# A change to a kernel

A Trainium2 kernel in Tile. Each change is traced through the code before it is run; then its result is given, and at the end why.

## The inputs

From the reference program:

~~~python
D_MODEL = 1024
BATCH = 1
SEQ = 512
DEPTH = 1
CHUNK = 64
EPS = 1e-6
D_A = D_MODEL
CONV_A = 3
D_B = D_MODEL
LRU_HEADS = 16
LRU_BW = D_B // LRU_HEADS
CONV_B = 4
LRU_C = 8.0
D_C = D_MODEL
RWKV_HEAD = 64
RWKV_HEADS = D_C // RWKV_HEAD
R_W = 64
R_A = 64
R_V = 32
R_G = 128
LNX_EPS = RWKV_HEAD * 1e-5
D_FF = 4 * D_MODEL
N_BRANCH = 3
COLS_A = 3 * D_A
COLS_B = 2 * D_B
COLS_GATE = N_BRANCH * D_MODEL
COLS_C = 3 * D_C + R_W + R_A + R_G
N_IN = COLS_A + COLS_B + COLS_GATE + COLS_C
DEPTH_2 = 2
GRID_W = 64
Q_BLOCK = 128
ROPE_THETA = 10000.0
MLA_HEADS = 8
MLA_Q_LORA = 512
MLA_KV_LORA = 256
MLA_NOPE = 64
MLA_ROPE = 32
MLA_V = 64
GQA_Q_HEADS = 8
GQA_KV_HEADS = 2
GQA_HEAD_DIM = 64
DIFF_HEADS = 8
DIFF_QK = 64
DIFF_V = 2 * DIFF_QK
REL_BUCKETS = 32
REL_MAX_DIST = 128
MOE_GROUPS = 4
MOE_EXPERTS_PER_GROUP = 8
MOE_EXPERTS = MOE_GROUPS * MOE_EXPERTS_PER_GROUP
MOE_TOP_K = 2
MOE_HIDDEN = 512
MOE_BLOCK = 128
AB_IN = sum(AB_SPLITS)
C_OUT = DIFF_HEADS * DIFF_V
def setup_inputs(seed=0):
    out = dict(first_inputs(seed))
    for name, value in second_inputs(seed + 1).items():
        if name != "x":
            out[name + "_2"] = value
    return out
def setup_inputs(seed=0):
    import zlib
    import numpy as np
    out = dict(_drawn_inputs(seed))
    spreads = {}
    factors = {'merge_b': 8.0,
     'lru_conv_b': 5.93,
     'lru_ba': 8.0,
     'lru_bi': 8.0,
     'rwkv_w2': 8.0,
     'rwkv_a0': 3.889,
     'rwkv_a2': 3.914,
     'rwkv_kk': 3.74,
     'rwkv_ka': 3.554,
     'rwkv_lnx_g': 3.142,
     'rwkv_lnx_b': 8.0,
     'norm_mix_2': 8.0,
     'norm_ffn_2': 4.076,
     'ab_q_a_norm_2': 8.0,
     'ab_w_qb_2': 3.135,
     'ab_kv_a_norm_2': 8.0,
     'ab_mla_qn_2': 8.0,
     'ab_mla_kn_2': 8.0,
     'ab_gqa_qn_2': 8.0,
     'ab_gqa_kn_2': 8.0,
     'c_qn_2': 8.0,
     'c_kn_2': 8.0,
     'c_lam_q1_2': 6.641,
     'c_lam_k1_2': 3.791,
     'c_lam_q2_2': 5.016,
     'c_lam_k2_2': 200.0,
     'c_subln_2': 8.0,
     'moe_b_group_2': 5.707,
     'moe_b_expert_2': 7.805}
    for name, (base, spread) in spreads.items():
        noise = np.random.default_rng([zlib.crc32(name.encode()), seed]).standard_normal(out[name].shape)
        drawn = base * np.exp(spread * noise) if base else spread * noise
        out[name] = __import__('jax').numpy.asarray(drawn.astype(out[name].dtype))
    for name, factor in factors.items():
        out[name] = (out[name] * factor).astype(out[name].dtype)
    return out
~~~

## The kernel

This version passes the check below. Parts that the changes do not touch are left out, as marked.

~~~python
import math
from contextlib import ExitStack
import numpy as np
import concourse.bass as bass
import concourse.tile as tile
from concourse import mybir
F32 = mybir.dt.float32
F32R = mybir.dt.float32r
I32 = mybir.dt.int32
AF = mybir.ActivationFunctionType
ALU = mybir.AluOpType
AX = mybir.AxisListType
PSUM = bass.MemoryType.PSUM
DRAM = bass.MemoryType.DRAM
P = 128
T = 512
# ... lines 17 to 22 stand in the diff
_VECS = ["norm1_g", "merge_ba", "merge_bb", "merge_bc", "ca0", "ca1", "ca2", "cb0", "cb1", "cb2", "cb3",
         "lru_conv_b", "lru_ba", "lru_bi", "lru_a_param", "mu_r", "mu_k", "mu_v", "rwkv_w0", "rwkv_a0",
         "rwkv_kk", "rwkv_ka", "rwkv_rk", "rwkv_lnx_g", "rwkv_lnx_b", "norm2_g"]
VI = {n: i for i, n in enumerate(_VECS)}
def _chan(v):
# ... lines 28 to 34 left out
def lay_out_first(i):
    g = lambda n: np.asarray(i[n])
    vec = {n: g(n)[0] for n in ["norm1_g", "lru_conv_b", "lru_ba", "lru_bi", "lru_a_param", "rwkv_w0", "rwkv_a0",
                                "rwkv_kk", "rwkv_ka", "rwkv_lnx_g", "rwkv_lnx_b", "norm2_g"]}
# ... lines 39 to 51 left out
    for j in range(NJ):
        for o in (base, base + D, base + 2 * D, D, 2 * D, 0, 3 * D, 4 * D, 5 * D, 6 * D, 7 * D):
            order.append(np.arange(o + j * P, o + (j + 1) * P))
    win = np.stack([np.ascontiguousarray(w_in[:, o]).reshape(NJ, P, P).transpose(1, 0, 2).reshape(P, D) for o in order])
    bd = []
    for n in ("lru_wa", "lru_wi"):
# ... lines 58 to 62 left out
        bd.append(b)
    return dict(
        x=np.ascontiguousarray(g("x")[0]), pv=pv, mul=mul, win=win,
        lru_w=np.ascontiguousarray(np.stack(bd, axis=1)),
        w2a2=np.ascontiguousarray(np.concatenate([g("rwkv_w2")[0], g("rwkv_a2")[0]], axis=0)),
# ... lines 68 to 73 left out
def shape_constants():
# ... lines 75 to 78 left out
    s, t = np.meshgrid(np.arange(L), np.arange(L), indexing="ij")
    m = np.concatenate([(s < t), (s <= t)], axis=1).astype(np.float32)
    mask = np.tile(m, (4, 1))
    reset = np.zeros((P, NCH, L + 1), np.float32)
# ... lines 83 to 86 left out
def split3(nc, hi, lo, full, eng_lo=None):
    nc.scalar.activation(hi, full, AF.Copy)
    (eng_lo or nc.vector).tensor_tensor(lo, full, hi.bitcast(F32), op=ALU.subtract)
# ... lines 90 to 93 left out
def row_squares(nc, K, ss, x, b, half, eng=None, junk=None):
    if eng is not None:
# ... lines 96 to 98 left out
    nc.scalar.activation(K.junk, x[:, b, half * T:(half + 1) * T], AF.Square, accum_out=ss[:, b, half:half + 1])
def inv_rms(nc, K, ss, b, n=D, eps=1e-6, scale=None):
    v = K.small.tile([P, 1], F32, tag="nv", name="nv", bufs=4)
    nc.vector.tensor_tensor(v, ss[:, b, 0:1], ss[:, b, 1:2], op=ALU.add)
    if scale is not None:
        nc.vector.tensor_scalar(v, v, scale, scale, op0=ALU.mult, op1=ALU.mult)
    nc.vector.tensor_scalar(v, v, 1.0 / n, eps, op0=ALU.mult, op1=ALU.add)
    r = K.small.tile([P, 1], F32, tag="nr", name="nr", bufs=8)
    nc.gpsimd.tensor_tensor(r, v, K.mhalf, op=ALU.pow)
    return r
def sums(K, name):
    return K.small.tile([P, 4, 2], F32, tag="ss" + name, name="ss" + name)
def weights(nc, K, src):
    raw = K.wp.tile([P, D], F32, tag="raw", name="raw", bufs=3)
    nc.sync.dma_start(raw, src)
# ... lines 114 to 122 left out
def channels(nc, K, ps, xn, gain, shift=None):
    for k in range(NJ):
        pt = to_channels(nc, K, ps, xn, k)
        if shift is None:
            nc.scalar.activation(K.hh[:, k], pt, AF.Copy, scale=gain(k))
            nc.vector.scalar_tensor_tensor(K.hl[:, k], pt, gain(k), K.hh[:, k].bitcast(F32), op0=ALU.mult, op1=ALU.subtract)
        else:
            nc.scalar.activation(K.hh[:, k], pt, AF.Identity, scale=gain(k), bias=shift(k))
            t = K.tmp.tile([P, T], F32, tag="lo", name="lo")
            nc.vector.scalar_tensor_tensor(t, pt, gain(k), K.hh[:, k].bitcast(F32), op0=ALU.mult, op1=ALU.subtract)
            nc.gpsimd.tensor_scalar(K.hl[:, k], t, 1.0, shift(k), op0=ALU.mult, op1=ALU.add)
def first_block(tc, K, d, stage=9, dbg=None):
# ... lines 135 to 138 left out
    pool2 = lambda name, bufs=1, **k: es2.enter_context(tc.tile_pool(name=name, bufs=bufs, **k))
    cst = pool2("cst1")
    ps = pool2("ps1", 3, space=PSUM)
    psx = pool2("psx1", 2, space=PSUM)
    psc = pool2("psc1", 1, space=PSUM)
    drp = pool2("drp", 2, space=DRAM)
    def load(shape, src, name, pl=cst, eng=nc.sync):
        t = pl.tile(shape, F32, name=name)
        eng.dma_start(t, src)
# ... lines 148 to 150 left out
    V = lambda n, j: pv[:, VI[n] * NJ + j: VI[n] * NJ + j + 1]
# ... lines 152 to 154 left out
    mask = load([P, 2 * L], d["mask"], "mask", eng=nc.scalar)
    reset = load([P, NCH * (L + 1)], d["reset"], "reset", eng=nc.scalar)
# ... lines 157 to 169 left out
    tp = pool2("tp", 2)
    der = {}
    def derive(name, *a, src, **k):
        t = cst.tile([P, NJ], F32, name="d_" + name)
        nc.vector.tensor_scalar(t, VV(src), *a, **k)
# ... lines 175 to 180 stand in the diff
    oml = cst.tile([P, 2], F32, name="oml")
    nc.vector.tensor_scalar(oml, mul, -1.0, 1.0, op0=ALU.mult, op1=ALU.add)
    sp = cst.tile([P, NJ], F32, name="sp")
    s_e = cst.tile([P, NJ], F32, name="s_e")
    s_y = cst.tile([P, NJ], F32, name="s_y")
# ... lines 186 to 204 left out
    nc.vector.memset(ecn, -EC / 16)
    ecp = cst.tile([P, 1], F32, name="ecp")
    nc.vector.memset(ecp, EC / 16)
    blk2 = cst.tile([P, 2], F32, name="blk2")
    nc.gpsimd.tensor_copy(blk2, blk[:, 0:P:64])
    blk2m = cst.tile([P, 2], F32, name="blk2m")
    nc.vector.tensor_scalar(blk2m, blk2, 1.0 / 64, None, op0=ALU.mult)
    cen = cst.tile([P, P], F32, name="cen")
    nc.vector.scalar_tensor_tensor(cen, blk, -1.0 / 64, ident, op0=ALU.mult, op1=ALU.add)
    def dense(idx, name):
        wh, wl = weights(nc, K, d["win"][idx])
        wh, wl = (t.rearrange("p (k f) -> p k f", f=P) for t in (wh, wl))
        o = ps.tile([P, T], F32, tag="mm", name="d_" + name)
        for k in range(NJ):
            mm3(nc, o, wh[:, k], wl[:, k], hh[:, k], hl[:, k], k == 0, k == NJ - 1)
        return o
    def shift(out, src, mu, om):
        nc.scalar.activation(out, src, AF.Copy, scale=om)
        nc.vector.scalar_tensor_tensor(out[:, 1:], src[:, :T - 1], mu, out[:, 1:], op0=ALU.mult, op1=ALU.add)
    xwa = cst.tile([P, T], F32, name="xwa")
    o = dense(0, "xwa")
    shift(xwa, o, mul[:, 0:1], oml[:, 0:1])
    nc.scalar.activation(xwa[:64], xwa[:64], AF.Tanh)
    xg = cst.tile([P, T], F32, name="xg")
    o = dense(1, "xg")
    shift(xg, o, mul[:, 1:2], oml[:, 1:2])
    nc.scalar.activation(xg, xg, AF.Tanh, scale=0.5)
    nc.vector.tensor_scalar(xg, xg, 0.5, 0.5, op0=ALU.mult, op1=ALU.add)
    NB = 2
    vz = [cst.tile([P, NCH, NB, 64], F32, name=f"vz{i}") for i in range(2)]
    psr = psc.tile([P, 2, NB, 64], F32, name="psr")
    nc.vector.memset(psr, 0.0)
    mt = {}
    m_t = {}
    def wtile(name, n=T):
        return tp.tile([P, n], F32, tag="t", name=name, bufs=K.nt)
    def wpart(src, name):
# ... lines 242 to 312 stand in the diff
        nc.vector.tensor_tensor(bv, bo, vs, op=ALU.mult)
        MT = rk.tile([P, NCH, 2 * L], F32, tag="MT", name="MT")
        BK = rk.tile([P, NCH, 64], F32, tag="BK", name="BK")
        for hb in range(2):
            pm = psx.tile([P, 8, 2 * L], F32, tag="x", name="pm")
            for c8 in range(8):
                c = hb * 8 + c8
                for h in range(2):
                    q = slice(64 * h, 64 * h + 64)
                    nc.tensor.matmul(pm[q, c8], bk[q, c].rearrange("p a l -> p (a l)"),
                                     ar[q, c].rearrange("p a l -> p (a l)"), start=True, stop=True,
                                     tile_position=(64 * h, 64 * h))
            nc.vector.tensor_tensor(MT[:, hb * 8:hb * 8 + 8], pm, mask.unsqueeze(1).to_broadcast([P, 8, 2 * L]), op=ALU.mult)
# ... lines 326 to 331 stand in the diff
                c = hb * 8 + c8
                for h in range(2):
                    q = slice(64 * h, 64 * h + 64)
# ... lines 335 to 340 stand in the diff
                c = hb * 8 + c8
                for h in range(2):
                    q = slice(64 * h, 64 * h + 64)
                    o = slice(64 * h + 32, 64 * h + 64)
                    nc.tensor.matmul(pb[o, c8], vs[q, c * L:(c + 1) * L], cen[q, q], start=True, stop=True,
                                     tile_position=(64 * h, 64 * h + 32))
# ... lines 347 to 352 stand in the diff
            for h in range(2):
                q = slice(64 * h, 64 * h + 64)
# ... lines 355 to 360 stand in the diff
                c = hb * 8 + c8
                for h in range(2):
                    o = slice(64 * h, 64 * h + 32)
                    o2 = slice(64 * h + 32, 64 * h + 64)
                    nc.tensor.matmul(pb[o, c8], MT[o2, c, 0:L], st["vz"][o2, c, jj], start=True, stop=True,
                                     tile_position=(64 * h + 32, 64 * h))
            for h in range(2):
                o = slice(64 * h, 64 * h + 32)
                nc.scalar.activation(st["vz"][o, hb * 8:hb * 8 + 8, jj], pb[o], AF.Copy)
        st["AM"].append(AM)
        st["ar"].append(ar)
        st["MT"].append(MT)
        st["BK"].append(BK)
        st["bv"].append(bv)
    def solve(st):
        n = NB * 2 * NCH
        at = tp.tile([n, L, L], F32, tag="at", name="at", bufs=1)
        xt = tp.tile([n, L, L], F32, tag="xt", name="xt", bufs=1)
        tm = tp.tile([n, L * L // 4 + 16], F32, tag="tm", name="tm", bufs=1)
        nc.sync.dma_start(at, st["ad"].rearrange("j h c s t -> (j h c) s t"))
        nc.gpsimd.memset(xt, 0.0)
        nc.gpsimd.memset(xt.rearrange("p s t -> p (s t)")[:, 0:L * L:L + 1], 1.0)
        for t in range(L - 1, 0, -1):
            w = L - t
            m = tm[:, :t * w].rearrange("p (s c) -> p s c", c=w)
            nc.vector.tensor_tensor(m, at[:, 0:t, t:t + 1].to_broadcast([n, t, w]),
                                    xt[:, t:t + 1, t:].to_broadcast([n, t, w]), op=ALU.mult)
            nc.vector.tensor_tensor(xt[:, 0:t, t:], xt[:, 0:t, t:], m, op=ALU.add)
        nc.sync.dma_start(st["td"].rearrange("j h c s t -> (j h c) s t"), xt)
        for jj in range(NB):
            TT = rk.tile([P, NCH, L], F32, tag="TT", name="TT", bufs=2)
            for h in range(2):
                for i in range(2):
                    nc.sync.dma_start(TT[64 * h + L * i:64 * h + L * i + L], st["td"][jj, h].rearrange("c s t -> s c t"))
# ... lines 395 to 400 stand in the diff
            for c in range(NCH):
                for h in range(2):
                    q = slice(64 * h, 64 * h + 64)
                    o = slice(64 * h + 32 * (c % 2), 64 * h + 32 * (c % 2) + 32)
# ... lines 405 to 410 stand in the diff
                    c = hb * 8 + c8
                    for h in range(2):
                        o = slice(64 * h, 64 * h + 32)
                        nc.tensor.matmul(pt[o, c8], TT[o, c], st["vz"][o, c, jj], start=True, stop=True, tile_position=(64 * h, 64 * h))
                for h in range(2):
                    o = slice(64 * h, 64 * h + 32)
                    nc.scalar.activation(st["vz"][o, hb * 8:hb * 8 + 8, jj], pt[o], AF.Copy)
    def chain(st):
        Vz = st["vz"]
        u0 = None
        ys = [psx.tile([P, T], F32, tag="y", name="y") for _ in range(NB)]
        heads = [(jj, h, slice(64 * h, 64 * h + 64)) for jj in range(NB) for h in range(2)]
        for c in range(NCH):
            uv = Vz[:, c]
            if c:
                for jj, h, q in heads:
                    nc.tensor.matmul(psr[64 * h:64 * h + 32, 0, jj], st["MT"][jj][q, c, 0:L], u0[q, jj], start=True, stop=True,
                                     tile_position=(64 * h, 64 * h))
                uv = tp.tile([P, NB, 64], F32, tag="uv", name="uv")
                nc.vector.tensor_tensor(uv, psr[:, 0], Vz[:, c], op=ALU.add)
            if c < NCH - 1:
                for jj, h, q in heads:
                    nc.tensor.matmul(psr[q, 1, jj], st["BK"][jj][q, c], uv[q, jj], start=True, stop=True,
                                     tile_position=(64 * h, 64 * h))
                un = tp.tile([P, NB, 64], F32, tag="un", name="un")
                wl = st["wl"][:, :, c:c + 1].to_broadcast([P, NB, 64])
                if c:
                    nc.vector.tensor_tensor(un, psr[:, 1], u0, op=ALU.add)
                    nc.vector.tensor_tensor(un, un, wl, op=ALU.mult)
                else:
                    nc.vector.tensor_tensor(un, psr[:, 1], wl, op=ALU.mult)
            for jj, h, q in heads:
                oo = ys[jj][q, c * L:(c + 1) * L]
                if c:
                    nc.tensor.matmul(oo, u0[q, jj], st["ar"][jj][q, c, 1], start=True, stop=False, tile_position=(64 * h, 64 * h))
# ... lines 446 to 469 stand in the diff
        return t
    def abg(j):
        i0 = 2 + 11 * j + 3
# ... lines 473 to 488 stand in the diff
        nc.scalar.activation(xb[:, 3:], o, AF.Copy)
        u = wtile("u")
        nc.gpsimd.tensor_scalar(u, xb[:, 3:], V("cb3", j), V("lru_conv_b", j), op0=ALU.mult, op1=ALU.add)
        for t in range(3):
            nc.vector.scalar_tensor_tensor(u, xb[:, t:t + T], V(f"cb{t}", j), u, op0=ALU.mult, op1=ALU.add)
        lru_w = tp.tile([P, 2, P], F32, tag="lruw", name="lruw")
        nc.scalar.dma_start(lru_w, d["lru_w"][:, :, j])
        ga = psx.tile([P, T], F32, tag="x", name="ga")
        nc.tensor.matmul(ga, lru_w[:, 0], u, start=True, stop=True)
        tg = wtile("tg")
        nc.scalar.activation(tg, ga, AF.Tanh, scale=0.5, bias=DV("hlru_ba", j))
        gi = psx.tile([P, T], F32, tag="x", name="gi")
        nc.tensor.matmul(gi, lru_w[:, 1], u, start=True, stop=True)
        ti = wtile("ti")
        nc.scalar.activation(ti, gi, AF.Tanh, scale=0.5, bias=DV("hlru_bi", j))
        nc.vector.scalar_tensor_tensor(u, ti, 1.0, u, op0=ALU.add, op1=ALU.mult)
        aa = wtile("aa")
        nc.scalar.activation(aa, tg, AF.Exp, scale=sp4n[:, j:j + 1], bias=sp4n[:, j:j + 1])
        for _ in range(3):
            nc.scalar.activation(aa, aa, AF.Square)
        nc.scalar.activation(tg, tg, AF.Tanh, scale=sp4[:, j:j + 1], bias=sp4[:, j:j + 1])
        nc.scalar.activation(ti, aa, AF.Square)
        nc.vector.scalar_tensor_tensor(tg, ti, 1.0, tg, op0=ALU.add, op1=ALU.mult)
        nc.scalar.activation(tg, tg, AF.Sqrt, scale=0.0625)
        nc.vector.memset(tg[:, 0:1], 0.25)
# ... lines 514 to 519 stand in the diff
        nc.gpsimd.tensor_scalar(g2_, g2_, math.sqrt(2 / math.pi) * 0.044715, math.sqrt(2 / math.pi), op0=ALU.mult, op1=ALU.add)
        nc.vector.tensor_tensor(g2_, g2_, o, op=ALU.mult)
# ... lines 522 to 563 stand in the diff
    for j in range(NJ):
        nc.scalar.activation(hh[:, j], m_t[j], AF.Copy, scale=0.5)
        nc.vector.scalar_tensor_tensor(hl[:, j], m_t[j], 0.5, hh[:, j].bitcast(F32), op0=ALU.mult, op1=ALU.subtract)
    es2.close()
    x = K.x = K.es.enter_context(tc.tile_pool(name="xp", bufs=1, reuse_waits="tile")).tile([P, 4, D], F32, name="x")
    K.tmp = K.es.enter_context(tc.tile_pool(name="tmp", bufs=2, reuse_waits="tile"))
    K.es_gm = ExitStack()
# ... lines 571 to 582 left out
    nc.scalar.dma_start(fg, d["final_g"].unsqueeze(0).to_broadcast([P, D]))
# ... lines 584 to 586 left out
    def tick():
        n_tick[0] += 1
        for _ in range(1 + n_tick[0] % 2):
            next(side, None)
    def rows_product(w, n, lhs, first_row=0, accs=(psa, psa), done=None):
        for half in range(2):
            acc = [accs[half].tile([P, T], F32, tag="acc" if accs[half] is psa else "mm", name="acc") for _ in range(4)]
# ... lines 594 to 616 left out
    if stage == 2:
        nc.sync.dma_start(dbg["xo"].rearrange("(b p) f -> p b f", p=P), x)
# ... lines 619 to 636 left out
    def final(b, half):
# ... lines 638 to 641 left out
        if half:
            r1 = inv_rms(nc, K, s1, b)
            r2 = inv_rms(nc, K, s2, b, scale=r1)
            nc.vector.tensor_scalar(xn[:, b], xn[:, b], r1, r2, op0=ALU.mult, op1=ALU.mult)
            K.r1.append(r1)
    K.r1 = []
# ... lines 648 to 651 left out
    for g in range(4):
        nxt = up(g + 1) if g < 3 else None
        if g == 3:
            for _ in side:
# ... lines 656 to 658 left out
    if stage == 3:
        nc.sync.dma_start(dbg["xo"].rearrange("(b p) f -> p b f", p=P), x)
# ... lines 661 to 673 left out
def second_constants():
    t = np.arange(T)
    mc, ms = _rope(t, 32)
    rc, rs = _rope(t // 64, 32)
    cc, cs = _rope(t % 64, 32)
    return dict(rope_m=np.ascontiguousarray(np.stack([_tok(mc), _tok(ms)], 1)),
                rope_g=np.ascontiguousarray(np.stack([_tok(np.stack([rc, cc], 1)), _tok(np.stack([rs, cs], 1))], 1)))
# ... lines 681 to 708 left out
def ada(tc, K, d, tp, ps):
# ... lines 710 to 712 left out
    th = K.small.tile([P, NJ], F32, tag="cth", name="cth")
    nc.scalar.activation(th, cond, AF.Tanh, scale=0.5)
    nc.vector.tensor_scalar(th, th, 0.5, 0.5, op0=ALU.mult, op1=ALU.add)
    nc.vector.tensor_tensor(cond, cond, th, op=ALU.mult)
    ab = K.cg.tile([P, 2 * 6 * NJ], F32, name="adab")
    nc.scalar.dma_start(ab, d["ada_b"])
    K.norms = K.cg.tile([P, 4 * NJ], F32, name="norms")
    nc.scalar.dma_start(K.norms, d["norms"])
    ones = K.ones
    K.mod = []
    for l in range(2):
        mod = K.cg.tile([P, 6, NJ], F32, name=f"mod{l}")
        for q in range(6):
            acc = tp.tile([P, D], F32, tag="adac", name="adac", bufs=2)
            for k in range(NJ):
                yield
# ... lines 729 to 738 left out
        K.mod.append(mod)
# ... lines 740 to 744 left out
def row_half(nc, K, o, out, col, h):
    for k in range(4):
        nc.tensor.matmul(o[:, k * P:(k + 1) * P], col[:, 4 * h + k:4 * h + k + 1].to_broadcast([P, P]), K.ident, start=True, stop=True)
# ... lines 748 to 750 left out
        row_half(nc, K, ps.tile([P, T], F32, tag="mm", name="rowp"), out, col, h)
def open_wp(tc, K, l):
    K.es_wp = ExitStack()
    K.wp = K.es_wp.enter_context(tc.tile_pool(name=f"wp{l}", bufs=2, side="right", reuse_waits="tile"))
# ... lines 755 to 757 left out
def ab_constants(tc, K, d, gm):
    nc = tc.nc
    c = K.ab = Ctx()
    def load(shape, src, name):
        t = gm.tile(shape, F32, name=name)
        nc.sync.dma_start(t, src)
# ... lines 764 to 766 left out
    rot = load([P, 256], d["ab_rot"].to_broadcast([P, 256]), "rot")
# ... lines 768 to 774 left out
    for z in range(2):
        nc.gpsimd.tensor_tensor(c.tm[:, z], rope_m[:, z].unsqueeze(2).to_broadcast([P, 4, 4, 16]),
                                rm.unsqueeze(1).to_broadcast([P, 4, 4, 16]), op=ALU.mult)
        for a in range(2):
            nc.gpsimd.tensor_tensor(c.tg[:, z, a], rope_g[:, z, :, a].unsqueeze(2).to_broadcast([P, 4, 6, 16]),
                                    rg[:, a].unsqueeze(1).to_broadcast([P, 4, 6, 16]), op=ALU.mult)
def piece(nc, K, src, gate=None):
    n = src.shape[-1]
    raw = K.wp.tile([P, D], F32, tag="raw", name="raw", bufs=3)[:, :n]
    nc.sync.dma_start(raw, src)
    if gate is not None:
        m = gate.shape[-1]
        rv = raw.rearrange("p (q f) -> p q f", f=m)
        nc.gpsimd.tensor_tensor(rv, rv, gate.unsqueeze(1).to_broadcast([P, n // m, m]), op=ALU.mult)
# ... lines 789 to 792 left out
def tok_product(nc, K, psa, w, n, kper, nk, lhs, gate=None):
    acc = [psa.tile([P, T], F32, tag="acc", name="acc")[:, :n] for _ in range(4)]
    for i in range(nk // kper):
        wh, wl = piece(nc, K, w[i], gate)
# ... lines 797 to 806 left out
def pow_rows(nc, K, ss, n, eps, out):
    nc.vector.tensor_scalar(out, ss, 1.0 / n, eps, op0=ALU.mult, op1=ALU.add)
    nc.gpsimd.tensor_tensor(out, out, K.mhalf.to_broadcast(list(out.shape)), op=ALU.pow)
# ... lines 810 to 816 left out
def scores(nc, S, qT, kT, rows, t):
    kw = dict(tile_position=(rows.start, 0)) if rows.stop - rows.start <= 64 else {}
# ... lines 819 to 821 left out
def pipeline(n, stages):
    last = max(lag for lag, _ in stages)
# ... lines 824 to 827 left out
def attention_ab(tc, K, d, dbg=None):
# ... lines 829 to 844 left out
    nc.sync.dma_start(fg, d["final_g"].unsqueeze(0).to_broadcast([P, D]))
# ... lines 846 to 849 left out
    for b, a in enumerate(tok_product(nc, K, psa, d["ab_kvg"], 256, 4, NJ, hlhs)):
        nc.scalar.activation(gq[:, b, 8:12].rearrange("p (h q) e -> p h q e", q=2),
                             a[:, :128].rearrange("p (h e) -> p h e", e=64).unsqueeze(2).to_broadcast([P, 2, 2, 64]), AF.Copy)
        nc.scalar.activation(vg[:, b].rearrange("p h e -> p (h e)"), a[:, 128:], AF.Copy)
    def head_stats(t, nh, e, b, tag):
        sq = tp.tile([P, 16 * 96], F32, tag="sq", name="sq", bufs=1)[:, :nh * e]
        nc.scalar.activation(sq, t[:, b].rearrange("p h e -> p (h e)"), AF.Square)
        ss = K.small.tile([P, nh], F32, tag="ss" + tag, name="ss" + tag)
        nc.vector.tensor_reduce(ss, sq.rearrange("p (h e) -> p h e", e=e), axis=AX.X, op=ALU.add)
# ... lines 859 to 861 left out
    def head_scale(t, nh, e, b, rr):
        nc.vector.tensor_tensor(t[:, b], t[:, b], rr.unsqueeze(2).to_broadcast([P, nh, e]), op=ALU.mult)
    def rotate(t, tab, n, m):
        h = [t[:, :, 16 * i:16 * i + 16].rearrange("p (g m) f -> p g m f", m=m) for i in range(2)]
        f = lambda z, i: tab[:, z, i:2 * n:2].unsqueeze(2).to_broadcast([P, n, m, 16])
# ... lines 867 to 872 left out
        nc.vector.tensor_tensor(h[0], a, b_, op=ALU.subtract)
# ... lines 874 to 882 left out
    st = qk.tile([P, 2, 4], F32, name="st")
    sr = qk.tile([P, 2, 4], F32, name="sr")
    for b, a in enumerate(tok_product(nc, K, psa, d["ab_cq"], 512, 2, NJ, hlhs)):
        nc.scalar.activation(cq[:, b], a, AF.Copy)
        nc.scalar.activation(K.junk, cq[:, b], AF.Square, accum_out=st[:, 0, b:b + 1])
    for b, a in enumerate(tok_product(nc, K, psa, d["ab_ckv"], 288, 2, NJ, hlhs)):
        nc.scalar.activation(ckv[:, b], a, AF.Copy)
        nc.scalar.activation(K.junk[:, :256], ckv[:, b, :256], AF.Square, accum_out=st[:, 1, b:b + 1])
# ... lines 891 to 895 left out
    for k in range(6):
        src = cq[:, :, k * P:(k + 1) * P] if k < 4 else ckv[:, :, (k - 4) * P:(k - 3) * P]
        pt = ps.tile([P, T], F32, tag="mm", name="pt")
        for b in range(4):
            nc.tensor.transpose(pt[:, b * P:(b + 1) * P], src[:, b], K.ident)
        nc.scalar.activation(cth[:, k], pt, AF.Copy, scale=lng[:, k:k + 1])
        nc.vector.scalar_tensor_tensor(ctl[:, k], pt, lng[:, k:k + 1], cth[:, k].bitcast(F32), op0=ALU.mult, op1=ALU.subtract)
    row_of(nc, K, ps, K.grow, K.mod[l][:, 2])
    for b in range(4):
        nc.vector.scalar_tensor_tensor(x[:, b], x[:, b], K.r1[b], fg, op0=ALU.mult, op1=ALU.mult)
# ... lines 906 to 909 left out
    for i in range(2):
        for b, a in enumerate(tok_product(nc, K, psa, d[f"ab_qb{i}"], 384, 2, 4, clhs)):
            nc.scalar.activation(mq[:, b, 4 * i:4 * i + 4].rearrange("p h e -> p (h e)"), a, AF.Copy, scale=sr[:, 0, b:b + 1])
    for i in range(2):
        for b, a in enumerate(tok_product(nc, K, psa, d[f"ab_kvb{i}"], 512, 2, 2, vlhs)):
            a4 = a.rearrange("p (h e) -> p h e", e=128)
            nc.scalar.activation(mq[:, b, 8 + 4 * i:12 + 4 * i, 0:64], a4[:, :, :64], AF.Copy, scale=sr[:, 1, b:b + 1])
            nc.scalar.activation(va[:, b, 4 * i:4 * i + 4], a4[:, :, 64:], AF.Copy, scale=sr[:, 1, b:b + 1])
    for b in range(4):
        nc.gpsimd.tensor_copy(mq[:, b, 8:16, 64:96], ckv[:, b, 256:288].unsqueeze(1).to_broadcast([P, 8, 32]))
# ... lines 920 to 927 left out
    def heads_T(src, n, tag, scale):
        pt = pst.tile([P, T], F32, tag="t", name="ht")
        for b in range(4):
            nc.tensor.transpose(pt[:n, b * P:(b + 1) * P], src[:, b], K.ident)
        h = qt.tile([P, T], F32R, tag=tag + "h", name=tag + "h")
        lo = qt.tile([P, T], F32R, tag=tag + "l", name=tag + "l")
        nc.scalar.activation(h[:n], pt[:n], AF.Copy, scale=scale)
        nc.vector.scalar_tensor_tensor(lo[:n], pt[:n], scale, h[:n].bitcast(F32), op0=ALU.mult, op1=ALU.subtract)
# ... lines 936 to 962 left out
    def soft(n):
# ... lines 964 to 970 left out
        nc.scalar.activation(pr, S, AF.Exp, bias=nm, accum_out=s)
# ... lines 972 to 984 left out
    def values(n):
# ... lines 986 to 989 left out
        for k in range(4):
            for i in range(2):
                v = vg[:, k, j // 2] if j < 4 else va[:, k, 2 * (j - 4) + i]
                nc.tensor.matmul(o[64 * i:64 * i + 64], v, PTs[2 * j + i][:, k], start=k == 0, stop=k == 3, tile_position=(0, 64 * i))
        j = (j + 4) % 8
        nc.scalar.activation(K.hh[:, j], o, AF.Copy)
        nc.vector.tensor_tensor(K.hl[:, j], o, K.hh[:, j].bitcast(F32), op=ALU.subtract)
# ... lines 997 to 1002 left out
    K.es_gr = ExitStack()
    K.grow = K.es_gr.enter_context(tc.tile_pool(name=f"gr{l}", bufs=1, side="right", reuse_waits="tile")).tile([P, D], F32, name="grow")
# ... lines 1005 to 1007 left out
        K.ss = sums(K, "x")
# ... lines 1009 to 1022 left out
def lay_out_moe(i):
# ... lines 1024 to 1026 left out
    for l in range(2):
        w = np.concatenate([g("moe_w_group")[l], g("moe_w_expert")[l].transpose(1, 0, 2).reshape(D, NE)], 1)
        w = np.concatenate([w, np.zeros((D, 28), w.dtype)], 1)
        wr.append(w.reshape(NJ, P, 64).transpose(1, 0, 2))
        br.append(np.concatenate([g("moe_b_group")[l], g("moe_b_expert")[l].reshape(NE)]))
# ... lines 1032 to 1035 left out
    K.es_moe, K.es_ew = ExitStack(), ExitStack()
    K.cm = cm = K.es_moe.enter_context(tc.tile_pool(name=f"cm{l}", bufs=1, reuse_waits="tile"))
    K.ew = K.es_ew.enter_context(tc.tile_pool(name=f"ew{l}", bufs=K.new, reuse_waits="tile"))
# ... lines 1039 to 1042 left out
    K.moe = (load([P, P], d["mo_tri"], "tri"), load([P, 256 + 16 + 8 + 5 * NE], d["mo_c"], "mc"),
             load([P, NJ, 64], d["mo_wr"][l], "wr"), load([P, 36], d["mo_br"][l:l + 1].to_broadcast([P, 36]), "br"))
def moe(tc, K, d, l, dbg=None):
# ... lines 1046 to 1057 left out
    V, G_, S_ = nc.vector, nc.gpsimd, nc.scalar
# ... lines 1059 to 1061 left out
    shift = K.mod[l][:, 3]
# ... lines 1063 to 1100 left out
        V.tensor_reduce(mx, v, axis=AX.X, op=ALU.max)
        q = tl(m, n)
        V.tensor_tensor(q, v, bc(mx.unsqueeze(2), m, n), op=ALU.is_equal)
        V.tensor_tensor(q, q, bc(im8[:, :n].unsqueeze(1), m, n), op=ALU.mult)
        mn = tl(m)
        V.tensor_reduce(mn, q, axis=AX.X, op=ALU.min)
# ... lines 1107 to 1113 left out
    V.tensor_tensor(ohs, oh1, oh2, op=ALU.add)
# ... lines 1115 to 1128 left out
    V.tensor_scalar(far, rank, float(CAP), BIG, op0=ALU.is_ge, op1=ALU.mult)
    V.tensor_tensor(sl_, rank, bc(e64.unsqueeze(2), NE, 4), op=ALU.add)
    V.tensor_tensor(far, far, sl_, op=ALU.add)
# ... lines 1132 to 1134 left out
    V.tensor_tensor(prod, A, by(far), op=ALU.mult)
    V.tensor_reduce(slot, prod, axis=AX.X, op=ALU.add)
# ... lines 1137 to 1161 left out
    V.tensor_tensor(ge, lg, bc(gmx.unsqueeze(2), 4, 4), op=ALU.subtract)
    S_.activation(ge, ge, AF.Exp)
    gs = tl(4)
    V.tensor_reduce(gs, ge, axis=AX.X, op=ALU.add)
    e2 = tl(4, 4)
    V.tensor_tensor(e2, m2.rearrange("p (b g) -> p b g", g=4), m1.rearrange("p (b g) -> p b g", g=4), op=ALU.subtract)
    V.tensor_tensor(e2, e2, ohg, op=ALU.mult)
    d2 = tl(4)
    V.tensor_reduce(d2, e2, axis=AX.X, op=ALU.add)
    S_.activation(d2, d2, AF.Exp)
    gate = tl(2, 4, keep=True)
    V.scalar_tensor_tensor(gs, d2, 1.0, gs, op0=ALU.add, op1=ALU.mult)
# ... lines 1174 to 1190 left out
        row_half(nc, K, px.tile([P, T], F32, tag="c", name="rowp"), g2b, K.mod[l][:, 5], h)
# ... lines 1192 to 1196 left out
    V.tensor_scalar(nb, cnt, float(CAP), None, op0=ALU.is_gt)
# ... lines 1198 to 1200 left out
    V.tensor_tensor_scan(inc, nb, nb, 0.0, op0=ALU.add, op1=ALU.bypass)
    exc = tl(NE)
    V.tensor_tensor(exc, inc, nb, op=ALU.subtract)
# ... lines 1204 to 1214 left out
    V.tensor_tensor(sl_, rank, bc(exc.unsqueeze(2), NE, 4), op=ALU.add)
    V.tensor_scalar(far, rank, float(CAP), BIG, op0=ALU.is_lt, op1=ALU.mult)
    V.tensor_tensor(sl_, sl_, far, op=ALU.subtract)
    V.tensor_tensor(prod, A, by(sl_), op=ALU.mult)
    V.tensor_reduce(oslot, prod, axis=AX.X, op=ALU.add)
# ... lines 1220 to 1228 left out
    def pair(q, xe):
        es2 = (2 * q, 2 * q + 1)
        c0 = (q % 2) * P
# ... lines 1232 to 1235 left out
        ys = [wk.tile([P, T], F32, tag="y", name="y") for _ in range(2)]
# ... lines 1237 to 1295 left out
def overflow(tc, K, d, l, k_):
    nc = tc.nc
    V, G_, S_ = nc.vector, nc.gpsimd, nc.scalar
# ... lines 1299 to 1309 left out
    with tc.For_i(0, nb, 1) as it:
        with tc.tile_pool(name=f"ow{l}", bufs=6, reuse_waits="tile") as ow, \
                tc.tile_pool(name=f"ok{l}", bufs=1, reuse_waits="tile") as wk, \
# ... lines 1313 to 1378 left out
            ys = wk.tile([P, T], F32, name="ys")
# ... lines 1380 to 1407 left out
    return dict(c_oh=(np.arange(32)[:, None] == bk[None]).astype(np.float32))
# ... lines 1409 to 1419 left out
def bias_rows(tc, K, d, wtile, ps):
    nc = tc.nc
    drf = K.dram.tile([8, NR], F32, name="drf")
    K.drb = K.dram.tile([8, P, NR], F32, name="drb")
    rb = wtile("rb_")
# ... lines 1425 to 1435 left out
    V, S_ = nc.vector, nc.scalar
# ... lines 1437 to 1450 left out
    K.cc = gains, sub, nlam
def mixer_c(tc, K, d, dbg=None):
    nc = tc.nc
    V, G_, S_ = nc.vector, nc.gpsimd, nc.scalar
# ... lines 1455 to 1470 left out
            row_squares(nc, K, ss, x, b, 1, V, tp.tile([P, T], F32, tag="sq", name="j2"))
# ... lines 1472 to 1478 left out
    for gi in range(2):
        for wi, nm in ((0 + gi, "q"), (2 + gi, "k"), (4 + gi, "v")):
            t = qk.tile([P, 4, 512], F32, name=f"c{nm}{gi}")
            for b, a in enumerate(tok_product(nc, K, psa, d["c_w"][wi], T, 2, NJ, hlhs)):
# ... lines 1483 to 1488 left out
                sq = tp.tile([P, T], F32, tag="sq", name="sq")
# ... lines 1490 to 1513 left out
        S_.activation(h, pt, AF.Copy, scale=g)
        V.scalar_tensor_tensor(lo, pt, g, h.bitcast(F32), op0=ALU.mult, op1=ALU.subtract)
        return h, lo
    st = {}
    def prepare(h):
# ... lines 1519 to 1526 left out
        src = K.drb[h]
        nc.sync.dma_start(c.Tb, bass.AP(tensor=src.tensor, offset=src.offset + 127, ap=[[NR - 1, P], [1, 896]]))
        c.rs = K.small.tile([P, 4, 2], F32, tag="rs", name="rs", bufs=3)
# ... lines 1530 to 1553 left out
        V.scalar_tensor_tensor(c.A[b], pr[1], rho, pr[0], op0=ALU.mult, op1=ALU.add)
# ... lines 1555 to 1562 left out
    def values(n):
# ... lines 1564 to 1571 left out
        sq = tp.tile([P, T], F32, tag="sq", name="osq")
# ... lines 1573 to 1579 left out
        G_.tensor_tensor(c.on, c.on, rr.unsqueeze(2).to_broadcast([P, 4, P]), op=ALU.mult)
# ... lines 1581 to 1603 left out
        K = Ctx()
        K.es = es
        pool = lambda n, b, **k: es.enter_context(tc.tile_pool(name=n, bufs=b, **k))
        K.cg = cg = pool("cg", 1)
        K.small = pool("sm", 2)
        K.dram = pool("dr", 1, space=DRAM)
        K.nt = 13
        K.ident = cg.tile([P, P], F32, name="ident")
        nc.scalar.dma_start(K.ident, d["ident"])
        K.mhalf = cg.tile([P, 1], F32, name="mhalf")
        nc.gpsimd.memset(K.mhalf, -0.5)
        K.ones = cg.tile([P, P], F32, name="ones")
        nc.gpsimd.memset(K.ones, 1.0)
        hp = pool("hp", 1)
        K.hh = hp.tile([P, NJ, T], F32R, name="hh")
        K.hl = hp.tile([P, NJ, T], F32R, name="hl")
        K.junk = cg.tile([P, T], mybir.dt.bfloat16, name="junk")
        K.d = d
        K.new = 9
# ... lines 1623 to 1640 left out
~~~

## The check

Each version is built for the chip and then run in the instruction-level simulator with its race detector on. The run must end, and the outputs must be finite and agree with the reference within bounds. A version can fail by a data race, a semaphore race, a deadlock, NaN or inf, wrong values, a read of memory that it has not written, or a refusal by the build. The simulator fills memory that was never written with NaN and refuses most reads of bytes that still belong to an earlier tile. Tile gives a tile its slot at its first write; tiles of one tag take their slots in the order in which the code first writes them, while other ready work may be reordered; a deadlock over slots is found when the kernel is built. The race detector takes semaphore waits and drains, with what follows from them, as order. Queue order serves between TensorE's matmuls and transposes, except in the row-tile case below; on another engine it does not order a compute instruction's write after an earlier compute instruction's read, whatever the distance. It also counts as data races, when nothing orders them, two engines on one PSUM bank and 32-partition quadrant, reads included; two matmuls from different row tiles of one tiling mode into one bank and quadrant; and two Pool instructions in which different Q7 cores both read or both write the same 16 partitions, the cores being counted from each operand's start partition. A wait on an engine's compute instruction covers its earlier compute instructions. Most reads of SBUF or PSUM bytes last written under another tensor's name are refused, padding included.

## Change 1, to the kernel above

~~~diff
--- before.py
+++ after.py
@@ -17,6 +17,7 @@
 D = 1024
 NJ = D // P
 L = 32
+FIRST_ORDER = [(n[0], int(n[1])) for n in "r0 r1 a0 r2 r3 a1 c0 c1 a2 r4 r5 a3 c2 c3 a4 r6 r7 a5 c4 c5 a6 a7 c6 c7".split()]
 NCH = T // L
 EC = math.exp(-0.5)
 EXPC = [0.999999996092, 0.499999535483, 0.166657695363, 0.0416029888995, 0.00812701823242, 0.00107323449927]
@@ -175,6 +176,7 @@
         der[name] = t
     for n in ("mu_r", "mu_k", "mu_v"):
         derive("om" + n, -1.0, 1.0, src=n, op0=ALU.mult, op1=ALU.add)
+    derive("1rwkv_ka", -0.5, 1.0, src="rwkv_ka", op0=ALU.mult, op1=ALU.add)
     for n in ("merge_ba", "merge_bb", "merge_bc", "lru_ba", "lru_bi", "rwkv_w0", "rwkv_a0", "rwkv_ka"):
         derive("h" + n, 0.5, None, src=n, op0=ALU.mult)
     DV = lambda n, j: der[n][:, j:j + 1]
@@ -242,71 +244,80 @@
         t = tp.tile([P, src.shape[-1]], F32, tag="wj" + name, name=name)
         nc.scalar.dma_start(t, src)
         return t
-    def head_rsqrt(sq, w, c, op):
+    def head_sums(sq, w, c, op):
         a = psx.tile([P, 4, 2], F32, tag="x", name="hsum")
         for b in range(4):
             nc.tensor.matmul(a[:, b], sq[:, b * P:(b + 1) * P], w, start=True, stop=True)
         r = K.small.tile([P, 4, 2], F32, tag="hr", name="hr")
         nc.vector.tensor_scalar(r, a, c, None, op0=op)
         nc.gpsimd.tensor_tensor(r, r, K.mhalf.unsqueeze(1).to_broadcast([P, 4, 2]), op=ALU.pow)
+        nc.vector.tensor_copy(sq.rearrange("p (c l) -> p c l", l=64),
+                              r.rearrange("p b h -> p (b h)").unsqueeze(2).to_broadcast([P, 8, 64]))
+        return sq
+    def head_turn(rb):
         o = psx.tile([P, T], F32, tag="x", name="hrb")
-        rb = wtile("rb")
-        nc.vector.tensor_copy(rb.rearrange("p (c l) -> p c l", l=64),
-                              r.rearrange("p b h -> p (b h)").unsqueeze(2).to_broadcast([P, 8, 64]))
         for b in range(4):
             nc.tensor.transpose(o[:, b * P:(b + 1) * P], rb[:, b * P:(b + 1) * P], ident)
         return o
     def rkv(j, st):
         jj = j % NB
-        b = j // NB
         i0 = 2 + 11 * j
-        rs, ks, vs = wtile("rs"), wtile("ks"), wtile("vs")
-        for n, t, q in (("r", rs, 0), ("k", ks, 1), ("v", vs, 2)):
+        t_ = {}
+        def mixed(n, q):
             o = dense(i0 + q, n)
-            shift(t, o, V("mu_" + n, j), DV("ommu_" + n, j))
+            t_[n] = wtile(n + "s")
+            shift(t_[n], o, V("mu_" + n, j), DV("ommu_" + n, j))
         z = psx.tile([P, T], F32, tag="x", name="z")
         w2a2 = wpart(d["w2a2"][:, j * P:(j + 1) * P], "w2a2")
         nc.tensor.matmul(z, w2a2[:64], xwa[:64], start=True, stop=True)
         th = wtile("th")
         nc.scalar.activation(th, z, AF.Tanh, scale=0.5, bias=DV("hrwkv_w0", j))
-        th3 = th.rearrange("p (c l) -> p c l", l=L)
+        az = psx.tile([P, T], F32, tag="x", name="az")
+        nc.tensor.matmul(az, w2a2[64:], xwa[64:], start=True, stop=True, tile_position=(64, 0))
+        ta = wtile("ta")
+        nc.scalar.activation(ta, az, AF.Tanh, scale=0.5, bias=DV("hrwkv_a0", j))
+        mixed("k", 1)
+        ks = t_["k"]
+        sq = wtile("sq")
+        nc.scalar.activation(sq, ks, AF.Square, scale=V("rwkv_kk", j))
         wc = rk.tile([P, NCH, L + 1], F32, tag="wc", name="wc", bufs=1)
         wi = rk.tile([P, NCH, L + 1], F32, tag="wi", name="wi", bufs=1)
         f2 = lambda t: t.rearrange("p c l -> p (c l)")
-        y = wtile("y")
-        y3 = y.rearrange("p (c l) -> p c l", l=L)
+        y3 = th.rearrange("p (c l) -> p c l", l=L)
         q = wc[:, :, 1:]
         nc.gpsimd.memset(wc[:, :, 0:1], 0.0)
-        nc.gpsimd.tensor_scalar(y, th, -0.5 * EC, -0.5 * EC, op0=ALU.mult, op1=ALU.add)
+        nc.gpsimd.tensor_scalar(th, th, -0.5 * EC, -0.5 * EC, op0=ALU.mult, op1=ALU.add)
         nc.vector.scalar_tensor_tensor(q, y3, EXPC[4] / EXPC[5], y3, op0=ALU.add, op1=ALU.mult)
         for n in (3, 2, 1, 0):
             nc.vector.scalar_tensor_tensor(q, q, EXPC[n] / EXPC[5], y3, op0=ALU.add, op1=ALU.mult)
         nc.vector.tensor_scalar(q, q, EXPC[5], 1.0, op0=ALU.mult, op1=ALU.add)
+        yield
+        mixed("r", 0)
+        rs = t_["r"]
+        rb = head_sums(sq, blk2, 1e-24, ALU.max)
         nc.vector.tensor_tensor_scan(f2(wc), f2(wc), reset, 0.0, op0=ALU.mult, op1=ALU.add)
         nc.vector.reciprocal(wi, wc)
         nc.gpsimd.tensor_copy(st["wl"][:, jj], wc[:, :, L:L + 1].rearrange("p c l -> p (c l)"))
-        az = psx.tile([P, T], F32, tag="x", name="az")
-        nc.tensor.matmul(az, w2a2[64:], xwa[64:], start=True, stop=True, tile_position=(64, 0))
-        ta = wtile("ta")
-        nc.scalar.activation(ta, az, AF.Tanh, scale=0.5, bias=DV("hrwkv_a0", j))
         kp = wtile("kp")
-        nc.gpsimd.tensor_scalar(kp, ta, 1.0, DV("hrwkv_ka", j), op0=ALU.subtract, op1=ALU.mult)
-        nc.vector.scalar_tensor_tensor(kp, kp, 1.0, ks, op0=ALU.add, op1=ALU.mult)
-        sq = wtile("sq")
-        nc.scalar.activation(sq, ks, AF.Square, scale=V("rwkv_kk", j))
-        rn = head_rsqrt(sq, blk2, 1e-24, ALU.max)
-        kk = wtile("kk")
+        nc.gpsimd.tensor_scalar(kp, ta, DV("hrwkv_ka", j), DV("1rwkv_ka", j), op0=ALU.mult, op1=ALU.add)
+        nc.vector.tensor_tensor(kp, kp, ks, op=ALU.mult)
+        nc.gpsimd.tensor_scalar(ta, ta, 0.5, 0.5, op0=ALU.mult, op1=ALU.add)
+        yield
+        mixed("v", 2)
+        vs = t_["v"]
+        rn = head_turn(rb)
+        kk = ks
         nc.vector.scalar_tensor_tensor(kk, ks, V("rwkv_kk", j), rn, op0=ALU.mult, op1=ALU.mult)
         c3 = lambda t: t.rearrange("p (c l) -> p c l", l=L)
         ar = rk.tile([P, NCH, 2, L], F32, tag="ar", name="ar")
         bk = rk.tile([P, NCH, 2, L], F32, tag="bk", name="bk", bufs=1)
         nc.vector.scalar_tensor_tensor(ar[:, :, 0], c3(kk), -1.0, wc[:, :, 0:L], op0=ALU.mult, op1=ALU.mult)
         nc.gpsimd.tensor_tensor(ar[:, :, 1], c3(rs), wc[:, :, 1:], op=ALU.mult)
-        nc.gpsimd.tensor_scalar(ta, ta, 0.5, 0.5, op0=ALU.mult, op1=ALU.add)
         nc.vector.tensor_tensor(kk, kk, ta, op=ALU.mult)
         nc.vector.tensor_tensor(bk[:, :, 0], c3(kk), wi[:, :, 1:], op=ALU.mult)
         nc.gpsimd.tensor_tensor(bk[:, :, 1], c3(kp), wi[:, :, 1:], op=ALU.mult)
         nc.vector.scalar_tensor_tensor(kp, kp, V("rwkv_rk", j), rs, op0=ALU.mult, op1=ALU.mult)
+        yield
         bo = psx.tile([P, T], F32, tag="x", name="bo")
         nc.tensor.matmul(bo, blk, kp, start=True, stop=True)
         bv = rk.tile([P, T], F32, tag="bv", name="bv")
@@ -326,6 +337,7 @@
         for h in range(2):
             q = slice(64 * h, 64 * h + L)
             nc.sync.dma_start(st["ad"][jj, h].rearrange("c s t -> s c t"), MT[q, :, 0:L])
+        yield
         for hb in range(2):
             pb = psx.tile([P, 8, 64], F32, tag="x", name="pb")
             for c8 in range(8):
@@ -335,6 +347,7 @@
                     nc.tensor.matmul(pb[q, c8], bk[q, c].rearrange("p a l -> p (a l)"), ident[q, q], start=True, stop=True,
                                      tile_position=(64 * h, 64 * h))
             nc.scalar.activation(BK[:, hb * 8:hb * 8 + 8], pb, AF.Copy)
+        yield
         for hb in range(2):
             pb = psx.tile([P, 8, 64], F32, tag="x", name="pvt")
             for c8 in range(8):
@@ -347,6 +360,7 @@
             for h in range(2):
                 o = slice(64 * h + 32, 64 * h + 64)
                 nc.scalar.activation(st["vz"][o, hb * 8:hb * 8 + 8, jj], pb[o], AF.Copy)
+        yield
         AM = rk.tile([P, NCH // 2, 64], F32, tag="AM", name="AM", bufs=2)
         pb = psx.tile([P, 8, 64], F32, tag="x", name="pam")
         for c in range(NCH):
@@ -355,6 +369,7 @@
                 o = slice(64 * h + 32 * (c % 2), 64 * h + 32 * (c % 2) + 32)
                 nc.tensor.matmul(pb[o, c // 2], ar[q, c, 0], ident[q, q], start=True, stop=True, tile_position=(64 * h, o.start))
         nc.scalar.activation(AM, pb, AF.Copy)
+        yield
         for hb in range(2):
             pb = psx.tile([P, 8, 64], F32, tag="x", name="pmv")
             for c8 in range(8):
@@ -395,6 +410,8 @@
             st["TT"].append(TT)
     def apply_solved(st):
         for jj in range(NB):
+            if jj:
+                yield
             TT = st["TT"][jj]
             AM, MT = st["AM"][jj], st["MT"][jj]
             pt = [psx.tile([P, NCH // 2, L], F32, tag="x", name="pta") for _ in range(2)]
@@ -405,6 +422,7 @@
                     nc.tensor.matmul(pt[c % 2][q, c // 2], AM[o, c // 2], TT[o, c], start=True, stop=True, tile_position=(o.start, 64 * h))
             for i in range(2):
                 nc.vector.tensor_copy(MT[:, i:NCH:2, 0:L], pt[i])
+            yield
             for hb in range(2):
                 pt = psx.tile([P, 8, 64], F32, tag="x", name="ptm")
                 for c8 in range(8):
@@ -446,24 +464,38 @@
                 nc.tensor.matmul(oo, uv[q, jj], st["MT"][jj][q, c, L:], start=c == 0, stop=True, tile_position=(64 * h, 64 * h))
             u0 = un
         return ys
+    gc, m_d = {}, set()
     def rwkv_out(j, st, y):
-        jj = j % NB
         ysb = wtile("ysb")
         nc.scalar.activation(ysb, y, AF.Copy)
         sq = wtile("sq")
         nc.scalar.activation(sq, ysb, AF.Square)
-        rn = head_rsqrt(sq, blk2m, 64 * 1e-5, ALU.add)
+        yield
+        rb = head_sums(sq, blk2m, 64 * 1e-5, ALU.add)
+        yield
+        rn = head_turn(rb)
         nc.vector.tensor_tensor(ysb, ysb, rn, op=ALU.mult)
         nc.gpsimd.tensor_scalar(ysb, ysb, V("rwkv_lnx_g", j), V("rwkv_lnx_b", j), op0=ALU.mult, op1=ALU.add)
-        nc.gpsimd.tensor_tensor(ysb, ysb, st["bv"][jj], op=ALU.add)
+        nc.gpsimd.tensor_tensor(ysb, ysb, st["bv"][j % NB], op=ALU.add)
         gg = psx.tile([P, T], F32, tag="x", name="gg")
         nc.tensor.matmul(gg, wpart(d["g2"][:, j * P:(j + 1) * P], "g2"), xg, start=True, stop=True)
         nc.vector.tensor_tensor(ysb, ysb, gg, op=ALU.mult)
-        t = gate(dense(2 + 11 * j + 10, "gc"), j, "c")
-        nc.vector.scalar_tensor_tensor(ysb, t, 1.0, ysb, op0=ALU.add, op1=ALU.mult)
-        if dbg and "qc" in dbg:
-            nc.sync.dma_start(dbg["qc"][j], ysb)
-        nc.gpsimd.tensor_tensor(m_t[j], m_t[j], ysb, op=ALU.add)
+        yield
+        while j not in m_d:
+            yield
+        m_ = reload_m(j)
+        while j not in gc:
+            yield
+        nc.vector.scalar_tensor_tensor(ysb, gc.pop(j), 1.0, ysb, op0=ALU.add, op1=ALU.mult)
+        nc.gpsimd.tensor_tensor(m_, m_, ysb, op=ALU.add)
+        m_t[j] = m_
+        if j < NJ - 2:
+            nc.sync.dma_start(dm[j], m_)
+    dm = K.dram.tile([NJ, P, T], F32, name="dm")
+    def reload_m(j):
+        m_ = wtile("m")
+        nc.sync.dma_start(m_, dm[j])
+        return m_
     def gate(o, j, n):
         t = wtile("gt" + n)
         nc.scalar.activation(t, o, AF.Tanh, scale=0.5, bias=DV("hmerge_b" + n, j))
@@ -473,16 +505,19 @@
         o = dense(i0, "c")
         cs = wtile("cs")
         nc.scalar.activation(cs, o, AF.Copy)
+        yield
         o = dense(i0 + 1, "x")
         cx = wtile("cx", T + 2)
         nc.gpsimd.memset(cx[:, 0:2], 0.0)
         nc.vector.tensor_tensor(cx[:, 2:], cs, o, op=ALU.mult)
         ya = wtile("ya")
-        nc.gpsimd.tensor_scalar(ya, cx[:, 2:], V("ca2", j), None, op0=ALU.mult)
+        nc.gpsimd.tensor_scalar(ya, cx[:, 2:], V("ca2", j), 0.0, op0=ALU.mult, op1=ALU.add)
         nc.vector.scalar_tensor_tensor(ya, cx[:, 0:T], V("ca0", j), ya, op0=ALU.mult, op1=ALU.add)
         nc.vector.scalar_tensor_tensor(ya, cx[:, 1:T + 1], V("ca1", j), ya, op0=ALU.mult, op1=ALU.add)
+        yield
         o = dense(i0 + 2, "b")
         nc.vector.tensor_tensor(ya, ya, o, op=ALU.mult)
+        yield
         o = dense(i0 + 3, "xb")
         xb = wtile("xb", T + 3)
         nc.gpsimd.memset(xb[:, 0:3], 0.0)
@@ -514,6 +549,7 @@
         nc.gpsimd.tensor_tensor(u, u, tg, op=ALU.mult)
         hb = wtile("hb")
         nc.vector.tensor_tensor_scan(hb, aa, u, 0.0, op0=ALU.mult, op1=ALU.add)
+        yield
         o = dense(i0 + 4, "gb")
         g2_ = wtile("gb2")
         nc.scalar.activation(g2_, o, AF.Square)
@@ -522,42 +558,73 @@
         nc.scalar.activation(g2_, g2_, AF.Tanh)
         nc.vector.scalar_tensor_tensor(g2_, g2_, 1.0, o, op0=ALU.add, op1=ALU.mult)
         nc.gpsimd.tensor_tensor(hb, hb, g2_, op=ALU.mult)
+        yield
         t = gate(dense(i0 + 5, "ga"), j, "a")
-        m_t[j] = wtile(f"m{j}")
-        nc.vector.scalar_tensor_tensor(m_t[j], t, 1.0, ya, op0=ALU.add, op1=ALU.mult)
+        m_ = wtile("m")
+        nc.vector.scalar_tensor_tensor(m_, t, 1.0, ya, op0=ALU.add, op1=ALU.mult)
         if dbg and "qa" in dbg:
-            nc.sync.dma_start(dbg["qa"][j], m_t[j])
+            nc.sync.dma_start(dbg["qa"][j], m_)
+        yield
         t = gate(dense(i0 + 6, "gb"), j, "b")
         nc.vector.scalar_tensor_tensor(hb, t, 1.0, hb, op0=ALU.add, op1=ALU.mult)
         if dbg and "qb" in dbg:
             nc.sync.dma_start(dbg["qb"][j], hb)
-        nc.gpsimd.tensor_tensor(m_t[j], m_t[j], hb, op=ALU.add)
+        nc.gpsimd.tensor_tensor(m_, m_, hb, op=ALU.add)
+        nc.sync.dma_start(dm[j], m_)
+        m_d.add(j)
     def new_state(b):
         return dict(wl=rk.tile([P, NB, NCH], F32, tag="wl", name="wl", bufs=2), vz=vz[b % 2],
                     ad=drp.tile([NB, 2, NCH, L, L], F32, tag="ad", name="ad"),
                     td=drp.tile([NB, 2, NCH, L, L], F32, tag="td", name="td"),
                     ar=[], MT=[], BK=[], bv=[], AM=[], TT=[])
     sts = {}
-    NBT = NJ // NB
-    sts[0] = new_state(0)
-    for j in range(NB):
-        rkv(j, sts[0])
-    for b in range(NBT):
+    sides = []
+    def batch(b):
         st = sts[b]
         solve(st)
-        abg(NB * b)
-        apply_solved(st)
-        st["y"] = chain(st)
-        abg(NB * b + 1)
-        if b == 0 and "c_oh" in d:
+        for _ in range(6):
+            yield
+        yield from apply_solved(st)
+        yield
+        ys = chain(st)
+        for _ in range(6):
+            yield
+        for j in range(NB):
+            sides.append(rwkv_out(NB * b + j, st, ys[j]))
+            yield
+    def step():
+        for g in list(sides):
+            if next(g, sides) is sides:
+                sides.remove(g)
+    def rkv_(j):
+        if j % NB == 0:
+            sts[j // NB] = new_state(j // NB)
+        def rest():
+            yield from g
+            if j % NB == NB - 1:
+                sides.append(batch(j // NB))
+        g = rkv(j, sts[j // NB])
+        for i in range(3):
+            next(g)
+            if i < 2:
+                step()
+        sides.append(rest())
+        step()
+    def abg_(j):
+        for _ in abg(j):
+            step()
+        step()
+    def gc_(j):
+        gc[j] = gate(dense(2 + 11 * j + 10, "gc"), j, "c")
+        step()
+    for kind, j in FIRST_ORDER:
+        {"r": rkv_, "a": abg_, "c": gc_}[kind](j)
+        if (kind, j) == ("a", 1) and "c_oh" in d:
             bias_rows(tc, K, d, wtile, psx)
-        if b < NBT - 1:
-            sts[b + 1] = new_state(b + 1)
-            rkv(NB * (b + 1), sts[b + 1])
-        for j in range(NB):
-            rwkv_out(NB * b + j, st, st["y"][j])
-        if b < NBT - 1:
-            rkv(NB * (b + 1) + 1, sts[b + 1])
+    while sides:
+        step()
+    for j in range(NJ - 2):
+        m_t[j] = reload_m(j)
     if stage == 1:
         for j in range(NJ):
             nc.sync.dma_start(dbg["m"][j], m_t[j])
~~~

### Trace

1. The hunks, in order:
 - `FIRST_ORDER`: a module list of 24 jobs.
 - `derive("1rwkv_ka", ...)`: one more [P, 8] constant in `cst`, 32 bytes of data.
 - `head_rsqrt` splits into `head_sums` (writes back into `sq`) and `head_turn` (PSUM tag "x").
 - `rkv` becomes a generator. `y`, `rb` and `kk` lose their own tag "t" tiles; `az`, `sq`, `kp` and `ta` move.
 - Yields go between the PSUM groups of `rkv` and `apply_solved`.
 - `rwkv_out` becomes a generator waiting on `m_d` and `gc`; `dm` is a new DRAM tile [8, 128, 512].
 - `abg` gets six yields; its `m_` goes to `dm[j]`.
 - `batch`, `step`, `rkv_`, `abg_`, `gc_` and a closing reload of `m_t[0..5]` replace the batch loop.

2. Arithmetic. The old kp was `(ta - 1)*hka`, then `(kp + 1)*ks`, which is (1 - hka + hka*ta)*ks. With hka = 0.5*ka the new pair gives `ta*hka + (1 - 0.5*ka)`, then times ks: equal. The derived constant is `-0.5*ka + 1.0`, written at setup before any read. Two [P,1] fp32 pointer scalars in a Pool `tensor_scalar` are the form `V("cb3", j), V("lru_conv_b", j)` takes. `ya` gains `+ 0.0`: same value.

3. Does writing `rb` into `sq` destroy a needed value? `sq` feeds only the four matmuls into `a`; `r` comes from `a`, and the copy into `sq` follows `r`. So the overwrite depends on those reads. It fills all 8*64 = 512 columns that `head_turn` transposes. Similarly `kk = ks`: `ks` was read by `Square` and by `kp` in earlier phases, and nothing wants raw `ks` afterwards. `th` is scaled in place and only `y3` reads it. `ta` becomes 0.5*ta + 0.5 after `kp` has read it; both are Pool operations on a tracked tile.

4. Generator mechanics. `for i in range(3): next(g)` stops at the yield before `bo`. `rest` needs five more nexts: masks and ad, BK, pvt, AM, pmv. With step calls numbered S1, S2, ...: r0 uses S1-3, r1 S4-6, a0 S7-13 (six yields plus one), r2 S14-16, r3 S17-19, a1 S20-26, c0 and c1 S27-28, a2 S29-35. rest0 runs at S3..S7 and rest1 at S6..S10, so `batch(0)` is appended at S10 with both entries in `AM`, `MT`, `ar`. `step` iterates a copy, so appending is safe; the sentinel `sides` is never yielded.

5. Batch 0 runs `solve` at S11, `apply_solved` pieces at S17-S20, `chain` at S21, and appends out0 at S27 and out1 at S28. Batch 1: rest3 ends at S23, solve at S24, apply S30-33, chain S34, out2/out3 appended S40/S41. Batch 2: solve S46, chain S56, outs S62/63. Batch 3: solve S68, chain S78, outs S84/85.

6. Tag "t", 13 slots. Inside `rkv` the most is th, ta, ks, sq, rs, kp, vs = 7, fewer after th dies. The previous job leaves at most vs and kp; kp goes in the first `rest` piece. That is about 9.
 `abg` phase 4 peaks at ya, u, tg, ti, aa, or about 6 with xb or hb. In a2 (S29-35) out0 and out1 add ysb0, sq0, ysb1, sq1 and gtc0, gtc1 at S29, when abg holds only cs; by phase 4 ysb1 and gtc1 remain: about 8.
 In a3 (S42-48), out2 finds 2 in `m_d` at S44, reloads m and waits for c2: ysb2, m, ysb3 beside about 6, so 9. a5 repeats this. At the end m_t[6], m_t[7] and six reloads make 8. Nothing reaches 13.

7. Do the waits of `rwkv_out` end? out2 waits for c2 at S49, out4 for c4 at S71. out6 first runs at S85, reloads at S88, after a6 (S79) and c6 (S87). out7 finishes in the drain loop at S89. Every j is in `m_d` and `gc`.

8. PSUM. Is an "x" tile (2 slots) held across a yield? `z`, `az`, `bo`, `pm`, `pb`, `hsum` are read in their own phase; `rn` is consumed by `kk` or `ysb` at once; `pt` of two is copied before its yield. No. The "y" pair of chain 0 is copied by out0 and out1 at S28/S29, before chain 1 at S34; the next is S41/42 before S56, then S63/64 before S78. The 3 + 4 + 1 banks are unchanged, and no matmul changes its row tile within a bank.

9. One-slot tiles. `bk` of r1 is written after S5, while rest0's last read of its `bk` (BK) is at S4. `wc` and `wi` are finished by phase 3, before the next phase 1. `at`, `xt`, `tm` serve solves at S11, S24, S46, S68: disjoint.

10. Two-slot tiles. AM2 is written at S19, AM0 read at S17. AM3 at S22, AM1 read at S19. TT of batch 1 is written at S24, after batch 0's reads at S17-S20. `wl` of batch 1 at S15 uses slot two; batch 2's comes at S37, after chain 0. `vz[0]` is next written near S40, after chain 0; `vz[1]` near S62, after chain 1 at S34.

11. The default depth of `rk` carries `ar`, `MT`, `BK`, `bv`. Previously `rkv(2)` came after `chain(0)`. Now ar3 is written before S19 and MT3 at S19, while ar0 and MT0 are read by chain 0 at S21. Four copies are needed. With three, pm of r3 would wait for ar0, and the later "ptm" x tile that chain 0 needs stands behind pm: a cycle. The creation of `rk` is left out. The printed `bufs=2` on AM and TT and `bufs=1` on bk, wc, wi show only that its default was probably something else. With four, ar4 (before S38) follows chain 0, bv4 (S38) follows out0's read at S30, and bv6 (S60) follows out2's at S43. Nothing printed shows it to be short.

12. `dm`. `abg` writes `dm[j]` before `m_d.add(j)`; `rwkv_out` reads it and, for j < 6, rewrites it; the closing reload reads that. The Trainium skill's DMA page says two DMAs on one queue are not ordered and the completion semaphore must be awaited. `dm` is a pool tile, as `ad` and `td` are, so its write-then-read pairs get those waits. m_t[6] and m_t[7] stay in SBUF. Each `dm[j]` is fully written before it is read, under one name.

13. Weighing. The dataflow is preserved and the counts of t, x, y, AM, TT and `wl` fit. The riskiest new access is chain 0's read of ar0/MT0 after r3 has written its own; it depends on the unseen depth of `rk`, and D would follow from a depth of three. The other new path, the `dm` round trip, is closed by `nc.sync.dma_start(dm[j], m_)` standing before `m_d.add(j)`. Forecast: it passes.

Verdict before the run: it passes the check (chance of passing: 73 in 100).

### Result

The version passed the check.

## Why change 1 passed

A near version produced NaN or inf:

~~~text
NonfiniteError: dm_350 has 65536 nan elements, 100%
~~~

From that version to this one:

~~~diff
--- before.py
+++ after.py
@@ -465,5 +465,5 @@
             u0 = un
         return ys
-    gc = {}
+    gc, m_d = {}, set()
     def rwkv_out(j, st, y):
         ysb = wtile("ysb")
@@ -471,5 +471,4 @@
         sq = wtile("sq")
         nc.scalar.activation(sq, ysb, AF.Square)
-        m_ = reload_m(j)
         yield
         rb = head_sums(sq, blk2m, 64 * 1e-5, ALU.add)
@@ -483,4 +482,7 @@
         nc.vector.tensor_tensor(ysb, ysb, gg, op=ALU.mult)
         yield
+        while j not in m_d:
+            yield
+        m_ = reload_m(j)
         while j not in gc:
             yield
@@ -570,4 +572,5 @@
         nc.gpsimd.tensor_tensor(m_, m_, hb, op=ALU.add)
         nc.sync.dma_start(dm[j], m_)
+        m_d.add(j)
     def new_state(b):
         return dict(wl=rk.tile([P, NB, NCH], F32, tag="wl", name="wl", bufs=2), vz=vz[b % 2],
~~~

The easiest place to break was the DRAM round trip of `m_`. A `rwkv_out` job can start before the matching `abg` job has finished. By the step count, the one for j = 3 first runs at S42, while `a3` issues `nc.sync.dma_start(dm[j], m_)` only just before S48. For j = 5 the times are S64 and S70.

The near version called `reload_m(j)` in that first phase, so it read `dm[3]` before its write stood in the program. Tile orders only accesses already traced, so no wait could help. The slab still held the simulator's NaN: 65536 elements is 128 * 512, one whole slab, which fits the message. The message gives no j; j = 3 is likely the first.

In the passing version `m_d.add(j)` follows the store, and `while j not in m_d:` holds the reload back, to S48 for j = 3. The read is then traced after the write, and the pool tile's dependency makes it wait. The deciding rule, NaN in memory never written, comes from the stated check. That a DMA that reads what an earlier DMA wrote must await the earlier one's completion is the Trainium skill's DMA page.

On a chip. No chip run of this version is shown, and a pass in the simulator leaves that open.

The trace in hindsight. Step 12 decided it: `dm[j]` is written before `m_d.add(j)`, and step 7 shows that every j gets there. Neither step says which jobs the guard really delays: j = 3 and j = 5; for the other six the store already precedes the job's first phase.

Step 11 rested on the left-out creation of `rk`, and step 13 ranked that doubt above the `dm` guard. The pass settles that `rk` is deep enough for `ar` and `MT`, and that the slots of tag "t" suffice, including the left-out `bias_rows`. A depth of three was not run.

To carry over. When generators interleave a producer and a consumer of a DRAM tile, count for every index, not only the first, whether the store is traced before the load; a load traced earlier gets no wait on it.
